# A change to a kernel

A Trainium2 kernel in raw Bass. Each change is traced through the code before it is run; then its result is given, and at the end why.

## The inputs

From the reference program:

~~~python
D_MODEL = 2048
BATCH = 1
SEQ = 256
DEPTH = 1
MLA_HEADS = 8
MLA_Q_RANK = 512
MLA_KV_RANK = 256
MLA_NOPE_DIM = 128
MLA_ROPE_DIM = 64
MLA_V_DIM = 128
MLA_QK_DIM = MLA_NOPE_DIM + MLA_ROPE_DIM
MLA_Q_BLOCK = 128
MOBA_HEADS = 8
MOBA_HEAD_DIM = 128
MOBA_BLOCK = 256
MOBA_TOPK = 3
MOBA_Q_CHUNK = 32
MLA_WIDTH = MLA_HEADS * MLA_V_DIM
MOBA_WIDTH = MOBA_HEADS * MOBA_HEAD_DIM
MIX_WIDTH = MLA_WIDTH + MOBA_WIDTH
IN_SPLITS = (MLA_Q_RANK, MLA_KV_RANK, MLA_ROPE_DIM, MOBA_WIDTH, MOBA_WIDTH, MOBA_WIDTH)
IN_PROJ_DIM = sum(IN_SPLITS)
FFN_DIM = 5632
ROPE_THETA = 10000.0
NORM_EPS = 1e-6
NEG_INF = -1e30
kernel_name = "hymba_mla_moba_macaron_block"
_drawn_inputs = setup_inputs
def setup_inputs(seed: int = 0) -> dict:
    key = jax.random.key(seed)
    ks = jax.random.split(key, 24)
    def w(k, fan_in, fan_out):
        return jax.random.normal(k, (DEPTH, fan_in, fan_out), jnp.float32) * fan_in ** -0.5
    def g(k, n):
        return 1.0 + 0.02 * jax.random.normal(k, (DEPTH, n), jnp.float32)
    return {
        "x": jax.random.normal(ks[0], (BATCH, SEQ, D_MODEL), jnp.float32),
        "ffn1_pre_g": g(ks[1], D_MODEL),
        "ffn1_w_gate": w(ks[2], D_MODEL, FFN_DIM),
        "ffn1_w_up": w(ks[3], D_MODEL, FFN_DIM),
        "ffn1_w_down": w(ks[4], FFN_DIM, D_MODEL),
        "ffn1_post_g": g(ks[5], D_MODEL),
        "mix_pre_g": g(ks[6], D_MODEL),
        "w_in": w(ks[7], D_MODEL, IN_PROJ_DIM),
        "mla_q_norm_g": g(ks[8], MLA_Q_RANK),
        "mla_kv_norm_g": g(ks[9], MLA_KV_RANK),
        "mla_w_uq": w(ks[10], MLA_Q_RANK, MLA_HEADS * MLA_QK_DIM),
        "mla_w_ukv": w(ks[11], MLA_KV_RANK, MLA_HEADS * (MLA_NOPE_DIM + MLA_V_DIM)),
        "mla_out_g": g(ks[12], MLA_WIDTH),
        "moba_out_g": g(ks[13], MOBA_WIDTH),
        "w_out": w(ks[14], MIX_WIDTH, D_MODEL),
        "mix_post_g": g(ks[15], D_MODEL),
        "ffn2_pre_g": g(ks[16], D_MODEL),
        "ffn2_w_gate": w(ks[17], D_MODEL, FFN_DIM),
        "ffn2_w_up": w(ks[18], D_MODEL, FFN_DIM),
        "ffn2_w_down": w(ks[19], FFN_DIM, D_MODEL),
        "ffn2_post_g": g(ks[20], D_MODEL),
    }
def setup_inputs(seed=0):
    import zlib
    import numpy as np
    out = dict(_drawn_inputs(seed))
    spreads = {}
    factors = {'ffn1_pre_g': 3.056,
     'ffn1_post_g': 4.423,
     'mla_q_norm_g': 6.387,
     'mla_kv_norm_g': 4.056,
     'mla_out_g': 22.667,
     'moba_out_g': 21.73,
     'mix_post_g': 10.629,
     'ffn2_pre_g': 19.875,
     'ffn2_post_g': 35.069}
    for name, (base, spread) in spreads.items():
        noise = np.random.default_rng([zlib.crc32(name.encode()), seed]).standard_normal(out[name].shape)
        drawn = base * np.exp(spread * noise) if base else spread * noise
        out[name] = __import__('jax').numpy.asarray(drawn.astype(out[name].dtype))
    for name, factor in factors.items():
        out[name] = (out[name] * factor).astype(out[name].dtype)
    return out
~~~

## The kernel

This version passes the check below. Parts that the changes do not touch are left out, as marked.

~~~python
from collections import namedtuple
from contextlib import ExitStack
import numpy as np
import concourse.bass as bass
from concourse import mybir
P = 128
TILES = 2
TOKENS = P * TILES
D = 2048
DC = D // P
FFN = 5632
FB = 256
N_FB = FFN // FB
FC = FFN // P
HEADS = 8
HD = 128
ROPE = 64
Q_RANK, KV_RANK = 512, 256
QC, KVC = Q_RANK // P, KV_RANK // P
BANK = 512
RAW = 4
PIECE = 2048
WARM = 20
ALIGN_PAD = 1920
EPS = 1e-6
MASKED = -1e30
MOBA_SCALE = float(HD) ** -0.5
MLA_SCALE = float(HD + ROPE) ** -0.5
IN_BLOCKS, UQ_BLOCKS, UKV_BLOCKS, OUT_BLOCKS = 8, 4, 4, 4
LAT = KV_RANK + ROPE
UQ_WIDTH = 2 * (HD + ROPE)
GU1 = 0
DOWN1 = GU1 + 4 * N_FB
IN = DOWN1 + FC
UQ = IN + 4 * IN_BLOCKS
UKV = UQ + UQ_BLOCKS
OUT = UKV + UKV_BLOCKS
GU2 = OUT + 4 * OUT_BLOCKS
DOWN2 = GU2 + 4 * N_FB
PIECES = DOWN2 + FC
HALF = FC // 2
B_GU1 = 0
B_IN = B_GU1 + N_FB
B_UQ = B_IN + IN_BLOCKS
B_UKV = B_UQ + UQ_BLOCKS
B_OUT = B_UKV + UKV_BLOCKS
B_GU2 = B_OUT
T_GU1 = 0
T_CQ = T_GU1 + N_FB
T_CKV = T_CQ + 1
T_QK = T_CKV + 1
T_UQ = T_QK + 4
T_UKV = T_UQ + UQ_BLOCKS
T_GU2 = T_UKV + UKV_BLOCKS
K_GU1 = T_GU1
K_QK, K_UQ, K_UKV, K_GU2 = T_QK - 1, T_UQ - 1, T_UKV - 1, T_GU2 - 1
G_Q, G_KV = 4 * DC, 4 * DC + QC
G_ROWS = 4 * DC + QC + KVC
VAR_STEPS, LAST_SUMS = 2 * (1 + 2 + 1 + 1 + 1 + 1 + 1 + OUT_BLOCKS + 1 + 1), 28
MOBA_TAB, MLA_TAB = 3 * HD // 2, 3 * ROPE // 2
(R_PRE1, R_POST1, R_PRE_MIX, R_Q, R_KV, R_MOBA, R_MLA, R_POST_MIX, R_PRE2, R_POST2) = range(10)
ALU = mybir.AluOpType
ACT = mybir.ActivationFunctionType
F32 = mybir.dt.float32
F32R = mybir.dt.float32r
BF16 = mybir.dt.bfloat16
Piece = namedtuple("Piece", "index slot fills split")
def piece(first, i=0, step=0):
    return Piece(first + step * i, first % RAW, first // RAW + (step // RAW) * i, first % 2)
def build_layer(nc, x, xT_in, stream, gains, post_gains, rope, out):
    ctx = ExitStack()
    with ctx:
        def sb(name, shape, dt=F32, stack=ctx):
            return stack.enter_context(nc.sbuf_tensor(name, shape, dt))
        def sem(name):
            return ctx.enter_context(nc.semaphore(name))
        sb("align_pad", [P, ALIGN_PAD // 4])
        rows = sb("rows", [P, TILES, D])
        raw = sb("raw", [P, RAW, PIECE])
        w_hi = sb("w_hi", [P, 2, PIECE], F32R)
        w_lo = sb("w_lo", [P, 2, PIECE], F32R)
        with ExitStack() as s:
            act_hi = sb("act_hi", [P, DC, TOKENS], F32R, s)
            act_lo = sb("act_lo", [P, DC, TOKENS], F32R, s)
# ... lines 85 to 102 left out
            silu = sb("silu", [P, TILES, FB], F32, s)
            hid = sb("hid", [P, TILES, FB], F32, s)
        with ExitStack() as s:
            sb("junk_at", [P, 2, 2, 2, TOKENS], F32, s)
            junk = sb("junk", [P, D], BF16, s)
        lat_hi = sb("lat_hi", [P, QC + KVC, TOKENS], F32R)
        lat_lo = sb("lat_lo", [P, QC + KVC, TOKENS], F32R)
        with ExitStack() as s:
            xT = sb("xT", [P, DC, TOKENS], F32, s)
        with ExitStack() as s:
            scaled = sb("scaled", [P, TILES, D], F32, s)
        with ExitStack() as s:
            lat = sb("lat", [P, TILES, Q_RANK + KV_RANK + ROPE], F32, s)
# ... lines 116 to 119 left out
        rot_a = sb("rot_a", [P, BANK])
        rot_b = sb("rot_b", [P, BANK])
        tab_r = sb("tab_r", [P, TILES, MOBA_TAB])
        gain_row = sb("gain_row", [P, D])
        ident = sb("ident", [P, P])
        mask = sb("mask", [P, 2 * P])
        gain = sb("gain", [P, G_ROWS])
# ... lines 127 to 130 left out
        rs = sb("rs", [P, 10, TILES])
        minus_half = sb("minus_half", [P, TILES])
        peak = sb("peak", [P, 2, TILES])
        shift = sb("shift", [P, 2, TILES])
        total = sb("total", [P, 2, TILES])
        rtotal = sb("rtotal", [P, 2, TILES])
        junk_mix = probs[:, 0, 0:256].bitcast(BF16)
        banks = ctx.enter_context(nc.psum_tensor("banks", [P, 8, BANK], F32))
        xT_landed = [sem(f"xT_landed{k}") for k in range(4)]
        rows_landed = [sem(f"rows_landed{t}") for t in range(TILES)]
        gains_landed = sem("gains_landed")
        tab_landed = sem("tab_landed")
        gain_row_landed = sem("gain_row_landed")
        raw_landed = [sem(f"raw_landed{s}") for s in range(RAW)]
# ... lines 145 to 148 left out
        hi_ready = sem("hi_ready")
        lo_ready = sem("lo_ready")
        hid_hi_ready = sem("hid_hi_ready")
        piece_used = sem("piece_used")
# ... lines 153 to 160 left out
        silu_ready = sem("silu_ready")
        taken = sem("taken")
        turned = sem("turned")
        kept = sem("kept")
# ... lines 165 to 169 left out
        first_landed = sem("first_landed")
        chunk_hi_ready = sem("chunk_hi_ready")
        chunk_lo_ready = sem("chunk_lo_ready")
        y_scaled = sem("y_scaled")
        last_bank_done = sem("last_bank_done")
        last_hid_ready = sem("last_hid_ready")
        last_hi_ready = sem("last_hi_ready")
# ... lines 177 to 190 left out
        def cut(t, slot, chunks, width):
            return t[:, slot, 0:chunks * width].rearrange("p (c n) -> p c n", c=chunks)
        def result(block, t):
            return banks[:, 2 * (block % 2) + t, :]
        def tile_of(t):
            return slice(t * P, (t + 1) * P)
        def quarter(k):
            return slice(k * BANK, (k + 1) * BANK)
        def down_banks(half, t):
            return ((6, 0), (2, 4))[half][t]
# ... lines 201 to 206 left out
            return act_hi[:, c, :], act_lo[:, c, :]
        def turned_chunk(turn, c):
            return xT[:, c, :] if turn == 0 else turn_at(turn, c // 4, c % 4)
        def rs_of(job, t=TILES - 1):
            return TILES * job + t + 1
        block = ctx.enter_context(nc.Block())
        @block.sync
        def _(sp):
# ... lines 215 to 217 left out
            def load(pc, width=PIECE):
                raw_free(pc)
                sp.dma_start(raw[:, pc.slot, 0:width], stream[bass.ds(pc.index, 1), :, 0:width]
                             .rearrange("o p n -> (o p) n")).then_inc(raw_landed[pc.slot], 16)
            def load_from(first, end):
                with sp.Fori(0, (end - first) // RAW) as i:
                    for n in range(RAW):
                        load(piece(first + n, i, RAW))
            def load_gain_row(n, uses):
                sp.wait_ge(y_scaled, uses)
                sp.dma_start(gain_row[:, :], post_gains[n, :].partition_broadcast(P)).then_inc(gain_row_landed, 16)
            sp.dma_start(raw[:, 0, 0:PIECE // 2], stream[0, :, 0:PIECE // 2]).then_inc(first_landed, 16)
# ... lines 230 to 235 left out
            for n in range(RAW, 2 * RAW):
                load(piece(n))
                if n - RAW < TILES:
                    sp.dma_start(rows[:, n - RAW, :], x_dram[:, n - RAW, :]).then_inc(rows_landed[n - RAW], 16)
            sp.dma_start(gain_row[:, :], post_gains[0, :].partition_broadcast(P)).then_inc(gain_row_landed, 16)
            sp.dma_start(tab[:, :, :], rope.rearrange("(t p) n -> p t n", p=P)).then_inc(tab_landed, 16)
            load_from(2 * RAW, IN + 4)
            for n in range(4, 8):
                load(piece(IN + n), 4 * LAT)
            load_from(IN + 8, IN + 12)
# ... lines 246 to 248 left out
                load(piece(UQ + n), QC * UQ_WIDTH)
            for n in range(UKV_BLOCKS):
                load(piece(UKV + n), KVC * BANK)
            load_from(OUT, GU2 + 4)
            load_gain_row(2, 4 + 2 * OUT_BLOCKS)
            load_from(GU2 + 4, PIECES)
            for t in range(TILES):
                for k in range(4):
                    sp.wait_ge(rows_ready, 24 + 4 * t + k + 1)
# ... lines 258 to 306 left out
        def _(act):
# ... lines 308 to 329 left out
            def gate(stage, b, parity):
                first, job = (B_GU1, R_PRE1) if stage == GU1 else (B_GU2, R_PRE2)
                if not (isinstance(b, int) and b == 0):
                    act.wait_ge(taken, 2 * first + 2 * b)
                for t in range(TILES):
                    nc.scalar.activation(silu[:, t, :], result(parity, t)[:, 0:FB], ACT.Silu,
                                         scale=rs[:, job, t:t + 1]).then_inc(silu_ready, 1)
            def keep_hidden(stage, b):
                first = T_GU1 if stage == GU1 else T_GU2
                act.wait_ge(turned, first + b + 1)
                nc.scalar.copy(hidT[:, bass.ds(2 * b, 2), :],
                               banks[:, 4, :].rearrange("p (c n) -> p c n", c=2)).then_inc(kept, 1)
            def gate_up(stage, turn):
# ... lines 343 to 380 left out
                gate(stage, 0, 0)
                take_high(piece(stage + 6))
                take_high(piece(stage + 7))
                keep_hidden(stage, 0)
                with act.Fori(0, (N_FB - 2) // 2) as n:
                    for e in range(2):
                        for i in range(4):
                            take_high(piece(stage + 8 + 4 * e + i, n, 8))
                            if i == 1:
                                gate(stage, 2 * n + (e + 1), (e + 1) % 2)
                        keep_hidden(stage, 2 * n + (e + 1))
            def take_high_down(pc, n):
                act.wait_ge(raw_landed[pc.slot], 16 * (pc.fills + 1))
                act.wait_ge(piece_used, pc.index - 1)
                nc.scalar.activation(w_hi[:, pc.split, :], raw[:, pc.slot, :], ACT.Copy).then_inc(hi_ready, 1)
                nc.scalar.copy(hid_split[:, pc.split, 0], hidT[:, bass.ds(2 * n, 2), :]).then_inc(hid_hi_ready, 1)
# ... lines 397 to 417 left out
            def down(gu_stage, stage):
                take_high_down(piece(stage), 0)
                take_high_down(piece(stage + 1), 1)
                gate(gu_stage, N_FB - 1, 1)
                keep_hidden(gu_stage, N_FB - 1)
                with act.Fori(0, (HALF - 2) // 4) as i:
                    for n in range(2, 6):
                        take_high_down(piece(stage + n, i, 4), 4 * i + n)
# ... lines 426 to 598 left out
        def _(dve):
            def take_low(pc, width=PIECE):
                dve.wait_ge(hi_ready, pc.index + 1)
                nc.vector.tensor_tensor(w_lo[:, pc.split, 0:width], raw[:, pc.slot, 0:width],
                                        w_hi[:, pc.split, 0:width], ALU.subtract).then_inc(lo_ready, 1)
# ... lines 604 to 613 left out
            def multiply_hidden(stage, b, parity):
# ... lines 615 to 617 left out
                for t in range(TILES):
                    dve.wait_ge(silu_ready, b * 2 + (2 * before + t + 1))
                    nc.vector.scalar_tensor_tensor(
                        out=hid[:, t, :], in0=result(parity, t)[:, FB:], scalar=rs[:, job, t:t + 1],
                        in1=silu[:, t, :], op0=ALU.mult, op1=ALU.mult).then_inc(taken, 1)
            def add_residual(job, turn, scale_last, following=None):
                def add(k, t):
                    if k == 0:
                        scale_last(t)
# ... lines 627 to 673 left out
            def gate_up(stage):
                take_low(piece(stage + 4))
                take_low(piece(stage + 5))
                dve.wait_ge(rs_ready, rs_of(R_PRE1 if stage == GU1 else R_PRE2))
                multiply_hidden(stage, 0, 0)
                take_low(piece(stage + 6))
                take_low(piece(stage + 7))
                with dve.Fori(0, (N_FB - 2) // 2) as n:
                    for e in range(2):
                        for i in range(4):
                            take_low(piece(stage + 8 + 4 * e + i, n, 8))
                            if i == 1:
                                multiply_hidden(stage, 2 * n + (e + 1), (e + 1) % 2)
            def take_low_down(pc, n, hid_base):
                dve.wait_ge(hi_ready, pc.index + 1)
                nc.vector.tensor_tensor(w_lo[:, pc.split, :], raw[:, pc.slot, :], w_hi[:, pc.split, :],
# ... lines 690 to 699 left out
            def down(gu_stage, stage, sums_before, gain_loads):
                base = DOWN1 if stage == DOWN1 else DOWN2 - FC
                take_low_down(piece(stage), 0, base)
                take_low_down(piece(stage + 1), 1, base)
                multiply_hidden(gu_stage, N_FB - 1, 1)
                with dve.Fori(0, (HALF - 2) // 4) as i:
                    for n in range(2, 6):
                        take_low_down(piece(stage + n, i, 4), 4 * i + n, base)
# ... lines 708 to 980 left out
        def _(pe):
            def three_passes(out_ap, hi, lo, rhs_hi, rhs_lo, start, stop, chain=False):
                nc.tensor.matmul(out_ap, hi, rhs_hi, start=start, stop=False, skip_group_check=chain)
                nc.tensor.matmul(out_ap, hi, rhs_lo, start=False, stop=False, skip_group_check=chain)
                return nc.tensor.matmul(out_ap, lo, rhs_hi, start=False, stop=stop, skip_group_check=chain)
# ... lines 986 to 1033 left out
                    turn(n_turn, 3)
                dense_piece(piece(at + 2), 2, blk, 0, BANK, n_turn)
                dense_piece(piece(at + 3), 3, blk, 0, BANK, n_turn)
            def turn_hidden(stage, b):
                blocks, keeps = ((B_GU1, K_GU1) if stage == GU1 else (B_GU2, K_GU2))
                if not (isinstance(b, int) and b == 0):
                    pe.wait_ge(kept, keeps + b)
                pe.wait_ge(taken, b * 2 + (2 * blocks + 2))
                for c in range(2):
                    for t in range(TILES):
# ... lines 1044 to 1046 left out
            def gate_up(stage, n_turn):
# ... lines 1048 to 1050 left out
                    dense_piece(piece(stage + 4 + i), i, blocks + 1, 1)
                    if i == 1:
                        turn_hidden(stage, 0)
                with pe.Fori(0, (N_FB - 2) // 2) as n:
                    for e in range(2):
                        for i in range(4):
                            dense_piece(piece(stage + 8 + 4 * e + i, n, 8), i, n * 2 + (blocks + 2 + e), e)
                            if i == 1:
                                turn_hidden(stage, n * 2 + (1 + e))
            def down_piece(pc, half, first=False):
                pe.wait_ge(lo_ready, pc.index + 1)
                rhs_hi, rhs_lo = cut(w_hi, pc.split, 2, D // 2), cut(w_lo, pc.split, 2, D // 2)
                for t in range(TILES):
                    b = down_banks(half, t)
                    for j in range(2):
                        hi = hid_split[:, pc.split, 0, j, tile_of(t)]
                        lo = hid_split[:, pc.split, 1, j, tile_of(t)]
                        for lhs, rhs in ((hi, rhs_hi), (hi, rhs_lo), (lo, rhs_hi)):
# ... lines 1069 to 1071 left out
                    mm.then_inc(piece_used if t else tile0_done, 1)
            def down(gu_stage, stage):
                blocks, keeps = ((B_GU1, K_GU1) if gu_stage == GU1 else (B_GU2, K_GU2))
                pe.wait_ge(taken, 2 * blocks + 2 * (N_FB - 1))
                down_piece(piece(stage), 0, True)
                turn_hidden(gu_stage, N_FB - 1)
                down_piece(piece(stage + 1), 0)
                with pe.Fori(0, (HALF - 2) // 4) as i:
                    for n in range(2, 6):
                        down_piece(piece(stage + n, i, 4), 0)
# ... lines 1082 to 1303 left out
    parts = []
# ... lines 1305 to 1308 left out
    return np.concatenate(parts, axis=1).astype(np.float32)
def lay_out_weights(w):
    stream = np.zeros((PIECES, P, PIECE), np.float32)
    def put(first, a):
        groups, cols, chunks, _, width = a.shape
        a = a.transpose(1, 0, 3, 2, 4).reshape(cols * groups, P, chunks * width)
        stream[first:first + cols * groups, :, 0:chunks * width] = a
    def cut_up(m, chunks, width):
        rows, cols = m.shape
        return m.reshape(rows // (chunks * P), chunks, P, cols // width, width).transpose(0, 3, 1, 2, 4)
    for n, gu, dn in ((1, GU1, DOWN1), (2, GU2, DOWN2)):
        gate, up = (cut_up(w[f"ffn{n}_w_{k}"][0], 4, FB) for k in ("gate", "up"))
        put(gu, np.concatenate([gate, up], axis=4))
        put(dn, cut_up(w[f"ffn{n}_w_down"][0], 2, D // 2))
    w_in = w["w_in"][0]
    rest = Q_RANK + LAT
    put(IN, cut_up(w_in[:, 0:Q_RANK], 4, BANK))
    put(IN + 4, cut_up(w_in[:, Q_RANK:rest], 4, LAT))
# ... lines 1327 to 1332 left out
def kernel(**inputs):
# ... lines 1334 to 1344 left out
        "post_gains": np.concatenate([w["ffn1_post_g"], w["mix_post_g"], w["ffn2_post_g"]]),
        "rope": rope_tables(),
    }
    nc = bacc.Bacc("TRN2", target_bir_lowering=False, num_devices=1)
    args = [nc.dram_tensor(f"in_{n}", a.shape, F32, kind="ExternalInput").ap() for n, a in arrays.items()]
    args.append(nc.dram_tensor("out_rows", (1, TOKENS, D), F32, kind="ExternalOutput").ap())
    build_layer(nc, *args)
    ins = {f"in_{n}": a for n, a in arrays.items()}
    return run_bass_kernel_spmd(nc, [ins], core_ids=[0]).results[0]["out_rows"]
~~~

## The check

Each version is built for the chip and then run in the instruction-level simulator with its race detector on. The run must end, and the outputs must be finite and agree with the reference within bounds. A version can fail by a data race, a semaphore race, a deadlock, NaN or inf, wrong values, a read of memory that it has not written, or a refusal by the build. The simulator fills memory that was never written with NaN and refuses most reads of bytes that still belong to an earlier tile. The race detector takes semaphore waits and drains, with what follows from them, as order. Queue order serves between TensorE's matmuls and transposes, except in the row-tile case below; on another engine it does not order a compute instruction's write after an earlier compute instruction's read, whatever the distance. It also counts as data races, when nothing orders them, two engines on one PSUM bank and 32-partition quadrant, reads included; two matmuls from different row tiles of one tiling mode into one bank and quadrant; and two Pool instructions in which different Q7 cores both read or both write the same 16 partitions, the cores being counted from each operand's start partition. A wait on an engine's compute instruction covers its earlier compute instructions. Most reads of SBUF or PSUM bytes last written under another tensor's name are refused, padding included.

## Change 1, to the kernel above

~~~diff
--- before.py
+++ after.py
@@ -21,7 +21,12 @@
 RAW = 4
 PIECE = 2048
 WARM = 20
+SCRATCH = 8192
 ALIGN_PAD = 1920
+UNITS = N_FB // 2
+PAIRS = 2
+W_CHUNKS = 2 * PAIRS
+OPERAND = PAIRS * BANK
 EPS = 1e-6
 MASKED = -1e30
 MOBA_SCALE = float(HD) ** -0.5
@@ -65,8 +70,29 @@
 F32R = mybir.dt.float32r
 BF16 = mybir.dt.bfloat16
 Piece = namedtuple("Piece", "index slot fills split")
+SLOT_SHIFT = (-(UNITS - 1), -(UNITS - 1), UNITS - 1, UNITS - 1)
+def fills_before(first, slot):
+    return first // RAW + SLOT_SHIFT[slot] * ((first >= DOWN1) + (first >= DOWN2))
 def piece(first, i=0, step=0):
-    return Piece(first + step * i, first % RAW, first // RAW + (step // RAW) * i, first % 2)
+    slot = first % RAW
+    return Piece(first + step * i, slot, fills_before(first, slot) + (step // RAW) * i, first % 2)
+L1, L2, L3, SUM4, L4, OP4, L5, L6 = range(8)
+UNIT_SLOT = {L1: 2, L2: 3, L3: 2, L4: 3, L5: 2, L6: 3}
+UNIT_FILL = {L1: 0, L2: 0, L3: 1, L4: 1, L5: 2, L6: 2}
+UNIT_FREE = {L1: -1, L2: 0, L3: 1, L4: 2, L5: 3, L6: 5}
+LOAD_SLOTS = (2, 3, 2, 0, 3, 1, 2, 3)
+def unit_piece(stage, u, k):
+    slot = UNIT_SLOT[k]
+    return Piece(u * 8 + (stage + k), slot, u * 3 + (fills_before(stage, slot) + 2 - 3 + UNIT_FILL[k]), slot % 2)
+def unit_fills(stage, u, slot):
+    return u + (fills_before(stage, slot) + 2 - 1)
+O_P1, O_P3, O_P7, O_P6, O_P5, O_P2, O_P4 = range(7)
+OP_SLOT = {O_P1: 0, O_P3: 1, O_P7: 0, O_P6: 1, O_P5: 0, O_P2: 1, O_P4: 0}
+A11, A21, A12, A22, S1, S2, S3, S4 = range(8)
+OP_ACT = {O_P1: A11, O_P2: A12, O_P3: S4, O_P4: A22, O_P5: S1, O_P6: S2, O_P7: S3}
+X_BANK, Y_BANK, Z_BANK = 5, 6, 7
+OP_BANK = {O_P1: X_BANK, O_P6: X_BANK, O_P5: X_BANK, O_P3: Y_BANK, O_P2: Y_BANK, O_P7: Z_BANK, O_P4: Z_BANK}
+OP_RAW = {O_P1: (0, 0), O_P3: (1, 1), O_P7: (1, 1), O_P6: (0, 0), O_P5: (0, 1), O_P2: (1, 0), O_P4: (1, 0)}
 def build_layer(nc, x, xT_in, stream, gains, post_gains, rope, out):
     ctx = ExitStack()
     with ctx:
@@ -75,6 +101,7 @@
         def sem(name):
             return ctx.enter_context(nc.semaphore(name))
         sb("align_pad", [P, ALIGN_PAD // 4])
+        op_lo = sb("op_lo", [P, 2, OPERAND], F32R)
         rows = sb("rows", [P, TILES, D])
         raw = sb("raw", [P, RAW, PIECE])
         w_hi = sb("w_hi", [P, 2, PIECE], F32R)
@@ -103,12 +130,20 @@
             silu = sb("silu", [P, TILES, FB], F32, s)
             hid = sb("hid", [P, TILES, FB], F32, s)
         with ExitStack() as s:
+            normed = sb("normed", [P, PAIRS, 8, P], F32, s)
+        with ExitStack() as s:
+            sb("part_at", [P, 2, BANK], F32, s)
+            part1 = sb("part1", [P, TILES, BANK], F32, s)
+        with ExitStack() as s:
             sb("junk_at", [P, 2, 2, 2, TOKENS], F32, s)
             junk = sb("junk", [P, D], BF16, s)
         lat_hi = sb("lat_hi", [P, QC + KVC, TOKENS], F32R)
         lat_lo = sb("lat_lo", [P, QC + KVC, TOKENS], F32R)
         with ExitStack() as s:
             xT = sb("xT", [P, DC, TOKENS], F32, s)
+        with ExitStack() as s:
+            pair_hi = sb("pair_hi", [P, PAIRS, 8, P], F32R, s)
+            pair_lo = sb("pair_lo", [P, PAIRS, 8, P], F32R, s)
         with ExitStack() as s:
             scaled = sb("scaled", [P, TILES, D], F32, s)
         with ExitStack() as s:
@@ -120,6 +155,8 @@
         rot_a = sb("rot_a", [P, BANK])
         rot_b = sb("rot_b", [P, BANK])
         tab_r = sb("tab_r", [P, TILES, MOBA_TAB])
+        with ExitStack() as s:
+            op_hi = sb("op_hi", [P, 2, OPERAND], F32R, s)
         gain_row = sb("gain_row", [P, D])
         ident = sb("ident", [P, P])
         mask = sb("mask", [P, 2 * P])
@@ -134,6 +171,8 @@
         shift = sb("shift", [P, 2, TILES])
         total = sb("total", [P, 2, TILES])
         rtotal = sb("rtotal", [P, 2, TILES])
+        part0 = sb("part0", [P, TILES, BANK])
+        rs_rows = part0[:, 0, 0:TOKENS].rearrange("p (t n) -> p t n", t=TILES)
         junk_mix = probs[:, 0, 0:256].bitcast(BF16)
         banks = ctx.enter_context(nc.psum_tensor("banks", [P, 8, BANK], F32))
         xT_landed = [sem(f"xT_landed{k}") for k in range(4)]
@@ -170,6 +209,18 @@
         first_landed = sem("first_landed")
         chunk_hi_ready = sem("chunk_hi_ready")
         chunk_lo_ready = sem("chunk_lo_ready")
+        op_hi_ready = sem("op_hi_ready")
+        op_lo_ready = sem("op_lo_ready")
+        op_used = sem("op_used")
+        sum_ready = sem("sum_ready")
+        part_kept = sem("part_kept")
+        parts_joined = sem("parts_joined")
+        block_mixed = sem("block_mixed")
+        rs_spread = sem("rs_spread")
+        rs_turned = sem("rs_turned")
+        norm_step = sem("norm_step")
+        pair_hi_ready = sem("pair_hi_ready")
+        pair_ready = sem("pair_ready")
         y_scaled = sem("y_scaled")
         last_bank_done = sem("last_bank_done")
         last_hid_ready = sem("last_hid_ready")
@@ -207,6 +258,13 @@
             return act_hi[:, c, :], act_lo[:, c, :]
         def turned_chunk(turn, c):
             return xT[:, c, :] if turn == 0 else turn_at(turn, c // 4, c % 4)
+        def op_raw(op):
+            slot, half = OP_RAW[op]
+            return raw[:, slot, half * OPERAND:(half + 1) * OPERAND]
+        def ffn(stage):
+            return 0 if stage == GU1 else 1
+        def per_unit(stage, u, count, n):
+            return u * count + (ffn(stage) * count * (UNITS - 1) - count + n)
         def rs_of(job, t=TILES - 1):
             return TILES * job + t + 1
         block = ctx.enter_context(nc.Block())
@@ -223,6 +281,16 @@
                 with sp.Fori(0, (end - first) // RAW) as i:
                     for n in range(RAW):
                         load(piece(first + n, i, RAW))
+            def load_units(stage):
+                for n in range(4):
+                    load(piece(stage + 8 + n))
+                with sp.Fori(0, UNITS - 1) as i:
+                    for n in range(8):
+                        at = i * 8 + (stage + 12 + n)
+                        load(Piece(at, LOAD_SLOTS[n], 0, 0))
+            def load_row_late(n, stage):
+                sp.wait_ge(piece_used, stage)
+                sp.dma_start(gain_row[:, :], post_gains[n, :].partition_broadcast(P)).then_inc(gain_row_landed, 16)
             def load_gain_row(n, uses):
                 sp.wait_ge(y_scaled, uses)
                 sp.dma_start(gain_row[:, :], post_gains[n, :].partition_broadcast(P)).then_inc(gain_row_landed, 16)
@@ -237,9 +305,11 @@
                 load(piece(n))
                 if n - RAW < TILES:
                     sp.dma_start(rows[:, n - RAW, :], x_dram[:, n - RAW, :]).then_inc(rows_landed[n - RAW], 16)
-            sp.dma_start(gain_row[:, :], post_gains[0, :].partition_broadcast(P)).then_inc(gain_row_landed, 16)
             sp.dma_start(tab[:, :, :], rope.rearrange("(t p) n -> p t n", p=P)).then_inc(tab_landed, 16)
-            load_from(2 * RAW, IN + 4)
+            load_units(GU1)
+            load_from(DOWN1 + 4, DOWN1 + 12)
+            load_row_late(0, DOWN1)
+            load_from(DOWN1 + 12, IN + 4)
             for n in range(4, 8):
                 load(piece(IN + n), 4 * LAT)
             load_from(IN + 8, IN + 12)
@@ -249,9 +319,11 @@
                 load(piece(UQ + n), QC * UQ_WIDTH)
             for n in range(UKV_BLOCKS):
                 load(piece(UKV + n), KVC * BANK)
-            load_from(OUT, GU2 + 4)
-            load_gain_row(2, 4 + 2 * OUT_BLOCKS)
-            load_from(GU2 + 4, PIECES)
+            load_from(OUT, GU2 + 8)
+            load_units(GU2)
+            load_from(DOWN2 + 4, DOWN2 + 12)
+            load_row_late(2, DOWN2)
+            load_from(DOWN2 + 12, PIECES)
             for t in range(TILES):
                 for k in range(4):
                     sp.wait_ge(rows_ready, 24 + 4 * t + k + 1)
@@ -334,9 +406,77 @@
                 for t in range(TILES):
                     nc.scalar.activation(silu[:, t, :], result(parity, t)[:, 0:FB], ACT.Silu,
                                          scale=rs[:, job, t:t + 1]).then_inc(silu_ready, 1)
-            def keep_hidden(stage, b):
+            def take_high_in(stage, u, k):
+                pc = unit_piece(stage, u, k)
+                act.wait_ge(raw_landed[pc.slot], 16 * (pc.fills + 1))
+                act.wait_ge(piece_used, u * 8 + (stage + UNIT_FREE[k]))
+                nc.scalar.activation(w_hi[:, pc.split, :], raw[:, pc.slot, :], ACT.Copy).then_inc(hi_ready, 1)
+            def operand_high(stage, u, op):
+                later = not (isinstance(u, int) and u == 1)
+                if op == O_P1:
+                    act.wait_ge(raw_landed[0], 16 * (unit_fills(stage, u, 0) + 1))
+                    if later:
+                        act.wait_ge(piece_used, u * 8 + (stage - 8 + OP4 + 1))
+                elif op == O_P3:
+                    act.wait_ge(raw_landed[1], 16 * (unit_fills(stage, u, 1) + 1))
+                    if later:
+                        act.wait_ge(piece_used, u * 8 + (stage - 8 + SUM4 + 1))
+                elif op == O_P7:
+                    act.wait_ge(sum_ready, per_unit(stage, u, 3, 1))
+                    act.wait_ge(op_used, per_unit(stage, u, 5, 1))
+                elif op == O_P6:
+                    act.wait_ge(sum_ready, per_unit(stage, u, 3, 3))
+                    act.wait_ge(op_used, per_unit(stage, u, 5, 2))
+                elif op == O_P5:
+                    act.wait_ge(sum_ready, per_unit(stage, u, 3, 2))
+                    act.wait_ge(op_used, per_unit(stage, u, 5, 3))
+                elif op == O_P2:
+                    act.wait_ge(op_used, per_unit(stage, u, 5, 4))
+                else:
+                    act.wait_ge(lo_ready, u * 8 + (stage + SUM4 + 1))
+                    act.wait_ge(op_used, per_unit(stage, u, 5, 5))
+                nc.scalar.activation(op_hi[:, OP_SLOT[op], :], op_raw(op), ACT.Copy)\
+                  .then_inc(hi_ready if op in (O_P2, O_P4) else op_hi_ready, 1)
+            def keep_part(stage, u, to, bank, used, n):
+                if n == 0 and not (isinstance(u, int) and u == 1):
+                    act.wait_ge(taken, u * 4 + 2 * (B_GU1 if stage == GU1 else B_GU2))
+                act.wait_ge(op_used, per_unit(stage, u, 5, used + 1))
+                nc.scalar.copy(to, banks[:, bank, :]).then_inc(part_kept, 1)
+            def gate_mixed(stage, order, part, mixes):
+                act.wait_ge(taken, order * 2 + 2 * (B_GU1 if stage == GU1 else B_GU2))
+                for t in range(TILES):
+                    act.wait_ge(block_mixed, mixes + t)
+                    nc.scalar.activation(silu[:, t, :], part[:, t, 0:FB], ACT.Silu).then_inc(silu_ready, 1)
+            def unit(stage, u, last=False):
+                if isinstance(u, int) and u == 1:
+                    act.wait_ge(piece_used, stage + 8)
+                    gate(stage, 1, 1)
+                else:
+                    gate_mixed(stage, u * 2 - 1, part0, per_unit(stage, u - 1, 4, 3))
+                operand_high(stage, u, O_P7)
+                keep_part(stage, u, part0[:, 0, :], X_BANK, O_P1, 0)
+                operand_high(stage, u, O_P6)
+                take_high_in(stage, u, L2)
+                keep_hidden(stage, 1 if isinstance(u, int) and u == 1 else u * 2 - 2, u * 2 - 1)
+                keep_part(stage, u, part1[:, 1, :], Z_BANK, O_P7, 1)
+                operand_high(stage, u, O_P5)
+                keep_part(stage, u, part0[:, 1, :], X_BANK, O_P6, 2)
+                take_high_in(stage, u, L3)
+                operand_high(stage, u, O_P2)
+                keep_part(stage, u, part1[:, 0, :], X_BANK, O_P5, 3)
+                take_high_in(stage, u, L4)
+                operand_high(stage, u, O_P4)
+                take_high_in(stage, u, L5)
+                gate_mixed(stage, u * 2, part1, per_unit(stage, u, 4, 1))
+                take_high_in(stage, u, L6)
+                keep_hidden(stage, u * 2 + 1, u * 2)
+                if not last:
+                    operand_high(stage, u + 1, O_P1)
+                    operand_high(stage, u + 1, O_P3)
+                    take_high_in(stage, u + 1, L1)
+            def keep_hidden(stage, b, order):
                 first = T_GU1 if stage == GU1 else T_GU2
-                act.wait_ge(turned, first + b + 1)
+                act.wait_ge(turned, order + (first + 1))
                 nc.scalar.copy(hidT[:, bass.ds(2 * b, 2), :],
                                banks[:, 4, :].rearrange("p (c n) -> p c n", c=2)).then_inc(kept, 1)
             def gate_up(stage, turn):
@@ -381,14 +521,16 @@
                 gate(stage, 0, 0)
                 take_high(piece(stage + 6))
                 take_high(piece(stage + 7))
-                keep_hidden(stage, 0)
-                with act.Fori(0, (N_FB - 2) // 2) as n:
-                    for e in range(2):
-                        for i in range(4):
-                            take_high(piece(stage + 8 + 4 * e + i, n, 8))
-                            if i == 1:
-                                gate(stage, 2 * n + (e + 1), (e + 1) % 2)
-                        keep_hidden(stage, 2 * n + (e + 1))
+                keep_hidden(stage, 0, 0)
+                act.wait_ge(norm_step, 5 * ffn(stage) + 5)
+                nc.scalar.copy(pair_hi[:, :, :, :], normed[:, :, :, :]).then_inc(pair_hi_ready, 1)
+                operand_high(stage, 1, O_P1)
+                operand_high(stage, 1, O_P3)
+                take_high_in(stage, 1, L1)
+                unit(stage, 1)
+                with act.Fori(0, UNITS - 3) as n:
+                    unit(stage, n + 2)
+                unit(stage, UNITS - 1, True)
             def take_high_down(pc, n):
                 act.wait_ge(raw_landed[pc.slot], 16 * (pc.fills + 1))
                 act.wait_ge(piece_used, pc.index - 1)
@@ -418,8 +560,8 @@
             def down(gu_stage, stage):
                 take_high_down(piece(stage), 0)
                 take_high_down(piece(stage + 1), 1)
-                gate(gu_stage, N_FB - 1, 1)
-                keep_hidden(gu_stage, N_FB - 1)
+                gate_mixed(gu_stage, N_FB - 1, part0, per_unit(gu_stage, UNITS - 1, 4, 3))
+                keep_hidden(gu_stage, N_FB - 2, N_FB - 1)
                 with act.Fori(0, (HALF - 2) // 4) as i:
                     for n in range(2, 6):
                         take_high_down(piece(stage + n, i, 4), 4 * i + n)
@@ -620,6 +762,109 @@
                     nc.vector.scalar_tensor_tensor(
                         out=hid[:, t, :], in0=result(parity, t)[:, FB:], scalar=rs[:, job, t:t + 1],
                         in1=silu[:, t, :], op0=ALU.mult, op1=ALU.mult).then_inc(taken, 1)
+            def take_low_in(stage, u, k):
+                pc = unit_piece(stage, u, k)
+                dve.wait_ge(hi_ready, pc.index + 1)
+                nc.vector.tensor_tensor(w_lo[:, pc.split, :], raw[:, pc.slot, :], w_hi[:, pc.split, :], ALU.subtract)\
+                  .then_inc(lo_ready, 1)
+            def operand_low(stage, u, op):
+                if op == O_P2:
+                    dve.wait_ge(hi_ready, u * 8 + (stage + SUM4 + 1))
+                elif op == O_P4:
+                    dve.wait_ge(hi_ready, u * 8 + (stage + OP4 + 1))
+                else:
+                    dve.wait_ge(op_hi_ready, per_unit(stage, u, 5, op + 1))
+                slot = OP_SLOT[op]
+                nc.vector.tensor_tensor(op_lo[:, slot, :], op_raw(op), op_hi[:, slot, :], ALU.subtract)\
+                  .then_inc(lo_ready if op == O_P4 else op_lo_ready, 1)
+            def first_sums(stage, u):
+                nc.vector.tensor_tensor(op_raw(O_P7), op_raw(O_P3), op_raw(O_P5), ALU.subtract).then_inc(sum_ready, 1)
+                nc.vector.tensor_tensor(op_raw(O_P5), op_raw(O_P5), op_raw(O_P1), ALU.subtract).then_inc(sum_ready, 1)
+                dve.wait_ge(sum_ready, per_unit(stage, u, 3, 2))
+                nc.vector.tensor_tensor(op_raw(O_P6), op_raw(O_P1), op_raw(O_P7), ALU.add).then_inc(sum_ready, 1)
+            def last_sum(stage, u):
+                dve.wait_ge(sum_ready, per_unit(stage, u, 3, 3))
+                nc.vector.tensor_tensor(op_raw(O_P4), op_raw(O_P2), op_raw(O_P6), ALU.subtract).then_inc(lo_ready, 1)
+            def join_part(part, t, other):
+                nc.vector.tensor_tensor(part[:, t, :], part[:, t, :], other, ALU.add).then_inc(parts_joined, 1)
+            def mix_block(stage, u, part, bank, used, joined):
+                job = R_PRE1 if stage == GU1 else R_PRE2
+                dve.wait_ge(piece_used, u * 8 + (stage + used + 1))
+                dve.wait_ge(parts_joined, per_unit(stage, u, 4, joined))
+                for t in range(TILES):
+                    nc.vector.scalar_tensor_tensor(
+                        out=part[:, t, :], in0=banks[:, bank + t, :], scalar=rs[:, job, t:t + 1],
+                        in1=part[:, t, :], op0=ALU.mult, op1=ALU.add).then_inc(block_mixed, 1)
+            def multiply_mixed(stage, order, part, mixes):
+                turns, before = (T_GU1, 0) if stage == GU1 else (T_GU2, N_FB)
+                dve.wait_ge(turned, order + turns)
+                for t in range(TILES):
+                    dve.wait_ge(block_mixed, mixes + t)
+                    dve.wait_ge(silu_ready, order * 2 + (2 * before + t + 1))
+                    nc.vector.tensor_tensor(hid[:, t, :], part[:, t, FB:], silu[:, t, :], ALU.mult).then_inc(taken, 1)
+            def unit(stage, u, last=False):
+                if isinstance(u, int) and u == 1:
+                    multiply_hidden(stage, 1, 1)
+                else:
+                    mix_block(stage, u - 1, part0, 0, L6, 4)
+                    multiply_mixed(stage, u * 2 - 1, part0, per_unit(stage, u - 1, 4, 3))
+                operand_low(stage, u, O_P7)
+                operand_low(stage, u, O_P6)
+                take_low_in(stage, u, L2)
+                operand_low(stage, u, O_P5)
+                take_low_in(stage, u, L3)
+                operand_low(stage, u, O_P2)
+                last_sum(stage, u)
+                dve.wait_ge(part_kept, per_unit(stage, u, 4, 4))
+                join_part(part1, 1, part1[:, 0, :])
+                dve.wait_ge(op_used, per_unit(stage, u, 5, O_P3 + 1))
+                join_part(part1, 0, banks[:, Y_BANK, :])
+                take_low_in(stage, u, L4)
+                operand_low(stage, u, O_P4)
+                mix_block(stage, u, part1, 2, L3, 2)
+                dve.wait_ge(piece_used, u * 8 + (stage + SUM4 + 1))
+                join_part(part0, 0, banks[:, Y_BANK, :])
+                multiply_mixed(stage, u * 2, part1, per_unit(stage, u, 4, 1))
+                take_low_in(stage, u, L5)
+                take_low_in(stage, u, L6)
+                dve.wait_ge(piece_used, u * 8 + (stage + OP4 + 1))
+                join_part(part0, 1, banks[:, Z_BANK, :])
+                if not last:
+                    operand_low(stage, u + 1, O_P1)
+                    operand_low(stage, u + 1, O_P3)
+                    first_sums(stage, u + 1)
+                    take_low_in(stage, u + 1, L1)
+            def spread_rs(stage):
+                job = R_PRE1 if stage == GU1 else R_PRE2
+                for t in range(TILES):
+                    ins = nc.vector.tensor_scalar(rs_rows[:, t, :], ident[:, :], 0.0, rs[:, job, t:t + 1],
+                                                  ALU.mult, ALU.add)
+                ins.then_inc(rs_spread, 1)
+                first = act_hi[:, 0:W_CHUNKS, :].rearrange("p (a k) n -> p a (k n)", a=PAIRS)
+                rest = act_lo[:, 0:W_CHUNKS, :].rearrange("p (a k) n -> p a (k n)", a=PAIRS)
+                to = normed[:, :, 0:4, :].rearrange("p a o n -> p a (o n)")
+                nc.vector.tensor_tensor(to, first, rest, ALU.add).then_inc(norm_step, 1)
+            def norm_pairs(stage):
+                def at(op):
+                    return normed[:, :, op, :]
+                dve.wait_ge(rs_turned, ffn(stage) + 1)
+                dve.wait_ge(norm_step, 5 * ffn(stage) + 1)
+                for a in range(PAIRS):
+                    both = normed[:, a, 0:4, :].rearrange("p (k t) n -> p k (t n)", k=2)
+                    row = banks[:, X_BANK, 0:TOKENS].unsqueeze(1).to_broadcast([P, 2, TOKENS])
+                    ins = nc.vector.tensor_tensor(both, both, row, ALU.mult)
+                ins.then_inc(norm_step, 1)
+                dve.wait_ge(norm_step, 5 * ffn(stage) + 2)
+                nc.vector.tensor_tensor(at(S3), at(A11), at(A21), ALU.subtract)
+                nc.vector.tensor_tensor(at(S1), at(A21), at(A22), ALU.add).then_inc(norm_step, 1)
+                dve.wait_ge(norm_step, 5 * ffn(stage) + 3)
+                nc.vector.tensor_tensor(at(S2), at(S1), at(A11), ALU.subtract).then_inc(norm_step, 1)
+                dve.wait_ge(norm_step, 5 * ffn(stage) + 4)
+                nc.vector.tensor_tensor(at(S4), at(A12), at(S2), ALU.subtract).then_inc(norm_step, 1)
+            def split_pairs(stage):
+                dve.wait_ge(pair_hi_ready, ffn(stage) + 1)
+                nc.vector.tensor_tensor(pair_lo[:, :, :, :], normed[:, :, :, :], pair_hi[:, :, :, :], ALU.subtract)\
+                  .then_inc(pair_ready, 1)
             def add_residual(job, turn, scale_last, following=None):
                 def add(k, t):
                     if k == 0:
@@ -676,14 +921,19 @@
                 take_low(piece(stage + 5))
                 dve.wait_ge(rs_ready, rs_of(R_PRE1 if stage == GU1 else R_PRE2))
                 multiply_hidden(stage, 0, 0)
+                spread_rs(stage)
                 take_low(piece(stage + 6))
+                norm_pairs(stage)
                 take_low(piece(stage + 7))
-                with dve.Fori(0, (N_FB - 2) // 2) as n:
-                    for e in range(2):
-                        for i in range(4):
-                            take_low(piece(stage + 8 + 4 * e + i, n, 8))
-                            if i == 1:
-                                multiply_hidden(stage, 2 * n + (e + 1), (e + 1) % 2)
+                split_pairs(stage)
+                operand_low(stage, 1, O_P1)
+                operand_low(stage, 1, O_P3)
+                first_sums(stage, 1)
+                take_low_in(stage, 1, L1)
+                unit(stage, 1)
+                with dve.Fori(0, UNITS - 3) as n:
+                    unit(stage, n + 2)
+                unit(stage, UNITS - 1, True)
             def take_low_down(pc, n, hid_base):
                 dve.wait_ge(hi_ready, pc.index + 1)
                 nc.vector.tensor_tensor(w_lo[:, pc.split, :], raw[:, pc.slot, :], w_hi[:, pc.split, :],
@@ -700,8 +950,9 @@
             def down(gu_stage, stage, sums_before, gain_loads):
                 base = DOWN1 if stage == DOWN1 else DOWN2 - FC
                 take_low_down(piece(stage), 0, base)
+                mix_block(gu_stage, UNITS - 1, part0, 0, L6, 4)
                 take_low_down(piece(stage + 1), 1, base)
-                multiply_hidden(gu_stage, N_FB - 1, 1)
+                multiply_mixed(gu_stage, N_FB - 1, part0, per_unit(gu_stage, UNITS - 1, 4, 3))
                 with dve.Fori(0, (HALF - 2) // 4) as i:
                     for n in range(2, 6):
                         take_low_down(piece(stage + n, i, 4), 4 * i + n, base)
@@ -1034,10 +1285,80 @@
                     turn(n_turn, 3)
                 dense_piece(piece(at + 2), 2, blk, 0, BANK, n_turn)
                 dense_piece(piece(at + 3), 3, blk, 0, BANK, n_turn)
+            def unit_dense(stage, u, k):
+                pc = unit_piece(stage, u, k)
+                first = isinstance(u, int) and u == 1
+                blocks = B_GU1 if stage == GU1 else B_GU2
+                bank, i = (2, k + 1) if k <= L3 else (0, (L4, L5, L6).index(k) + 1)
+                pe.wait_ge(lo_ready, pc.index + 1)
+                if k == L1 and first:
+                    pe.wait_ge(taken, 2 * blocks + 4)
+                elif k == L1:
+                    pe.wait_ge(block_mixed, per_unit(stage, u - 1, 4, 2))
+                elif k == L4 and not first:
+                    pe.wait_ge(block_mixed, per_unit(stage, u - 1, 4, 4))
+                rhs_hi, rhs_lo = cut(w_hi, pc.split, 4, BANK), cut(w_lo, pc.split, 4, BANK)
+                for j in range(4):
+                    c = 4 * i + j
+                    for t in range(TILES):
+                        mm = three_passes(banks[:, bank + t, :], act_hi[:, c, tile_of(t)], act_lo[:, c, tile_of(t)],
+                                          rhs_hi[:, j, :], rhs_lo[:, j, :], start=(c == W_CHUNKS), stop=(c == DC - 1))
+                mm.then_inc(piece_used, 1)
+            def product(stage, u, op):
+                first = isinstance(u, int) and u == 1
+                if op == O_P4:
+                    pe.wait_ge(lo_ready, u * 8 + (stage + OP4 + 1))
+                else:
+                    pe.wait_ge(op_lo_ready, per_unit(stage, u, 6, op + 1))
+                if op == O_P1 and first:
+                    pe.wait_ge(pair_ready, ffn(stage) + 1)
+                elif op == O_P1:
+                    pe.wait_ge(part_kept, per_unit(stage, u - 1, 4, 4))
+                elif op == O_P3 and not first:
+                    pe.wait_ge(parts_joined, per_unit(stage, u - 1, 4, 3))
+                elif op == O_P7 and not first:
+                    pe.wait_ge(parts_joined, per_unit(stage, u - 1, 4, 4))
+                elif op == O_P6:
+                    pe.wait_ge(part_kept, per_unit(stage, u, 4, 1))
+                elif op == O_P5:
+                    pe.wait_ge(part_kept, per_unit(stage, u, 4, 3))
+                elif op == O_P2:
+                    pe.wait_ge(parts_joined, per_unit(stage, u, 4, 2))
+                elif op == O_P4:
+                    pe.wait_ge(part_kept, per_unit(stage, u, 4, 2))
+                slot, a = OP_SLOT[op], OP_ACT[op]
+                fresh = op in (O_P1, O_P3, O_P2, O_P7)
+                for n in range(PAIRS):
+                    mm = three_passes(banks[:, OP_BANK[op], :], pair_hi[:, n, a, :], pair_lo[:, n, a, :],
+                                      op_hi[:, slot, quarter(n)], op_lo[:, slot, quarter(n)],
+                                      start=fresh and n == 0, stop=n == PAIRS - 1, chain=True)
+                mm.then_inc(piece_used if op in (O_P2, O_P4) else op_used, 1)
+            def unit(stage, u):
+                product(stage, u, O_P1)
+                product(stage, u, O_P3)
+                unit_dense(stage, u, L1)
+                turn_hidden(stage, u * 2 - 1)
+                product(stage, u, O_P7)
+                product(stage, u, O_P6)
+                unit_dense(stage, u, L2)
+                product(stage, u, O_P5)
+                unit_dense(stage, u, L3)
+                product(stage, u, O_P2)
+                unit_dense(stage, u, L4)
+                turn_hidden(stage, u * 2)
+                product(stage, u, O_P4)
+                unit_dense(stage, u, L5)
+                unit_dense(stage, u, L6)
+            def turn_rs(stage):
+                pe.wait_ge(rs_spread, ffn(stage) + 1)
+                for t in range(TILES):
+                    mm = nc.tensor.matmul(banks[:, X_BANK, tile_of(t)], rs_rows[:, t, :], ident[:, :],
+                                          start=True, stop=True)
+                mm.then_inc(rs_turned, 1)
             def turn_hidden(stage, b):
                 blocks, keeps = ((B_GU1, K_GU1) if stage == GU1 else (B_GU2, K_GU2))
                 if not (isinstance(b, int) and b == 0):
-                    pe.wait_ge(kept, keeps + b)
+                    pe.wait_ge(kept, b + keeps)
                 pe.wait_ge(taken, b * 2 + (2 * blocks + 2))
                 for c in range(2):
                     for t in range(TILES):
@@ -1051,17 +1372,18 @@
                     dense_piece(piece(stage + 4 + i), i, blocks + 1, 1)
                     if i == 1:
                         turn_hidden(stage, 0)
-                with pe.Fori(0, (N_FB - 2) // 2) as n:
-                    for e in range(2):
-                        for i in range(4):
-                            dense_piece(piece(stage + 8 + 4 * e + i, n, 8), i, n * 2 + (blocks + 2 + e), e)
-                            if i == 1:
-                                turn_hidden(stage, n * 2 + (1 + e))
-            def down_piece(pc, half, first=False):
+                        turn_rs(stage)
+                unit(stage, 1)
+                with pe.Fori(0, UNITS - 3) as n:
+                    unit(stage, n + 2)
+                unit(stage, UNITS - 1)
+            def down_piece(pc, half, first=False, mixes=None):
                 pe.wait_ge(lo_ready, pc.index + 1)
                 rhs_hi, rhs_lo = cut(w_hi, pc.split, 2, D // 2), cut(w_lo, pc.split, 2, D // 2)
                 for t in range(TILES):
                     b = down_banks(half, t)
+                    if t and mixes is not None:
+                        pe.wait_ge(block_mixed, mixes)
                     for j in range(2):
                         hi = hid_split[:, pc.split, 0, j, tile_of(t)]
                         lo = hid_split[:, pc.split, 1, j, tile_of(t)]
@@ -1072,10 +1394,10 @@
                     mm.then_inc(piece_used if t else tile0_done, 1)
             def down(gu_stage, stage):
                 blocks, keeps = ((B_GU1, K_GU1) if gu_stage == GU1 else (B_GU2, K_GU2))
-                pe.wait_ge(taken, 2 * blocks + 2 * (N_FB - 1))
-                down_piece(piece(stage), 0, True)
+                pe.wait_ge(parts_joined, per_unit(gu_stage, UNITS - 1, 4, 4))
+                down_piece(piece(stage), 0, True, per_unit(gu_stage, UNITS - 1, 4, 4))
+                down_piece(piece(stage + 1), 0)
                 turn_hidden(gu_stage, N_FB - 1)
-                down_piece(piece(stage + 1), 0)
                 with pe.Fori(0, (HALF - 2) // 4) as i:
                     for n in range(2, 6):
                         down_piece(piece(stage + n, i, 4), 0)
@@ -1318,8 +1640,27 @@
         return m.reshape(rows // (chunks * P), chunks, P, cols // width, width).transpose(0, 3, 1, 2, 4)
     for n, gu, dn in ((1, GU1, DOWN1), (2, GU2, DOWN2)):
         gate, up = (cut_up(w[f"ffn{n}_w_{k}"][0], 4, FB) for k in ("gate", "up"))
-        put(gu, np.concatenate([gate, up], axis=4))
+        both = np.concatenate([gate, up], axis=4)
+        put(gu, both[:, 0:2])
         put(dn, cut_up(w[f"ffn{n}_w_down"][0], 2, D // 2))
+        first = stream[dn:dn + 4].copy()
+        blocks = both.transpose(1, 0, 2, 3, 4).reshape(N_FB, DC, P, BANK)
+        def side_by_side(parts):
+            return np.concatenate(parts, axis=1)
+        def plain(b, i):
+            return side_by_side([blocks[b, 4 * i + j] for j in range(4)])
+        def paired(u, k):
+            return side_by_side([blocks[2 * u + e, 2 * a + k] for e in range(2) for a in range(PAIRS)])
+        def loaded_ahead(u):
+            if u < UNITS:
+                return paired(u, 0), paired(u, 1), plain(2 * u + 1, 1), plain(2 * u + 1, 2)
+            return tuple(first)
+        stream[gu + 8:gu + 12] = loaded_ahead(1)
+        for u in range(1, UNITS):
+            first_w, second_w, first_l, second_l = loaded_ahead(u + 1)
+            stream[gu + 4 + 8 * u:gu + 12 + 8 * u] = (
+                plain(2 * u + 1, 3), plain(2 * u, 1), plain(2 * u, 2), first_w, plain(2 * u, 3), second_w,
+                first_l, second_l)
     w_in = w["w_in"][0]
     rest = Q_RANK + LAT
     put(IN, cut_up(w_in[:, 0:Q_RANK], 4, BANK))
@@ -1345,7 +1686,7 @@
         "post_gains": np.concatenate([w["ffn1_post_g"], w["mix_post_g"], w["ffn2_post_g"]]),
         "rope": rope_tables(),
     }
-    nc = bacc.Bacc("TRN2", target_bir_lowering=False, num_devices=1)
+    nc = bacc.Bacc("TRN2", target_bir_lowering=False, num_devices=1, dynamic_dma_scratch_size=SCRATCH)
     args = [nc.dram_tensor(f"in_{n}", a.shape, F32, kind="ExternalInput").ap() for n, a in arrays.items()]
     args.append(nc.dram_tensor("out_rows", (1, TOKENS, D), F32, kind="ExternalOutput").ap())
     build_layer(nc, *args)
~~~

### Trace

1. Hunks in order, without judgement.
 - Constants: DMA scratch 8192, `UNITS` = 11, `PAIRS` = 2, `OPERAND` = 1024. Slot and fill tables for `raw`, operand slots, banks X=5, Y=6, Z=7.
 - Buffers: `op_lo` (8 KiB), `normed`/`part1` in the reused region near `silu`/`hid`, `pair_hi`/`pair_lo` over `xT`, `op_hi` over `gain_row`, `part0` (4 KiB) with the view `rs_rows`. Twelve new semaphores.
 - SP: `load_units`, `load_row_late`.
 - ACT: `take_high_in`, `operand_high`, `keep_part`, `gate_mixed`, `unit`.
 - DVE: `operand_low`, `first_sums`, `last_sum`, `join_part`, `mix_block`, `multiply_mixed`, `spread_rs`, `norm_pairs`, `split_pairs`.
 - PE: `product`, `unit_dense`, `turn_rs`, new `down` order.
 - Host: stream reordered; builder scratch argument.

2. Algebra. Chunk 2a+k, tokens (t n), gives the order A11, A21, A12, A22 in `normed`. `paired(u, k)` puts B11, B12 in slot 0 and B21, B22 in slot 1. `first_sums` makes T3 = B22−B12 at (1,1), T1 = B12−B11 at (0,1), T2 = B11+T3 at (0,0); `last_sum` makes B21−T2 at (1,0), the negated T4. X holds P1, then P1+P6, then P1+P6+P5. Z holds P7, then P7+P4. The joins give C11 = P1+P2, C21 = P1+P6+P7+P4, C12 = P1+P6+P5+P3, C22 = P1+P6+P5+P7. This is the Winograd form, signs right. The plain part gets `rs` in `mix_block`, and the paired part got it through `turn_rs`.

3. Do the counts line up? `piece_used` per unit: L1, L2, L3, P2, L4, P4, L5, L6, eight. For u=1 these are pieces 8 to 15; for u=10, 80 to 87; then `DOWN1` = 88. ACT's `hi_ready` order is L1, L2, L3, P2, L4, P4, L5, L6, and DVE's `lo_ready` is the same with `last_sum` as the fourth. `op_used` is five, `op_lo_ready` six. These agree.

4. Slots. `load_units` loads pieces 8 to 11 into slots 0 to 3, then eight per trip into 2,3,2,0,3,1,2,3. At u=1 slot 2 has had two fills, and L1's `fills` is 3−1+0 = 2. At `DOWN1` slot 0 has 2+10 = 12 fills and `fills_before` gives 22−10 = 12; slot 2 has 32 and gives 22+10. Stream rows 84 to 91 hold L3, L4, L5, down 0, L6, down 1, 2, 3, matching. `raw_free` is left out and its wait is not guessed at.

5. Block order. Turn 1 is block 1; turn 2u is block 2u+1; turn 2u−1 for u≥2 is block 2u−2. At the end, turn 20 is block 21 and turn 21 is block 20, as `keep_hidden(gu_stage, N_FB - 2, N_FB - 1)` says. `down` reads block 20 only at n=20. No cycle is seen: PE's first down piece waits for the last `mix_block`, which DVE issues after `take_low_down` of that piece and which waits for `piece_used` 88 already due.

6. PSUM. Y and Z are rewritten after `parts_joined`, X after `part_kept`; `down` waits for the fourth join before banks 6 and 7, and for `block_mixed` before banks 0 and 1. By the Trainium skill's PSUM page, `first_mm` clears bits over the whole bank of the written quadrants. P6, P5 and P4 start without it in a bank whose bits P1 or P7 set, with no other group inside, so they add.

7. `op_hi` is 2·1024·4 = 8192 bytes, exactly `gain_row`. The late load waits for `piece_used` ≥ 88, after the last product, and rewrites it under its own name before use. That closes.

8. Same-engine rewrites on DVE. The check does not take DVE queue order as ordering a write after an earlier read. Trace u=1 from `gate_up`:
 - `operand_low(stage, 1, O_P3)` waits `op_hi_ready` ≥ 2, reads `op_raw(O_P3)`, which is `raw[:, 1, 1024:2048]`, and increments `op_lo_ready`.
 - `first_sums` then issues at once `nc.vector.tensor_tensor(op_raw(O_P7), op_raw(O_P3), op_raw(O_P5), ALU.subtract)`. `OP_RAW[O_P7]` is (1, 1), the same bytes.
 Does any wait lie between the two? The first `dve.wait_ge` in `first_sums` is on `sum_ready` ≥ 2, after two writes. The earlier wait, on ACT's high half of P3, depends on ACT only and does not cover DVE's low half. Nothing orders the read before the write.

9. The second sum writes `op_raw(O_P5)` at (0, 1), `raw[:, 0, 1024:2048]`, which the first sum reads. There is no wait between them either. The third sum is covered: `sum_ready` ≥ 2 stands before it and covers the earlier `operand_low(O_P1)`.

10. `last_sum` writes `op_raw(O_P4)`, (1, 0), just after `operand_low(O_P2)` read (1, 0). Its wait is `sum_ready` of 3, met long before and saying nothing about that low half. The same pattern again: `join_part(part1, 1, part1[:, 0, :])` reads `part1[:, 0, :]` and `join_part(part1, 0, ...)` writes it, with only a wait on PE's `op_used` for P3 between, which predates the first join.

11. Could ACT or PE supply the order indirectly? For step 8 no wait stands between the instructions at all. The Trainium skill's VectorE page describes a start-to-start DRAIN gap after each DVE op but says it is not a data-visibility fence, and the detector counts waits and explicit drains. The code has no explicit drain here.

12. Weighing: the algebra, counts, slots and banks hold. The DVE rewrites of `raw` in `first_sums` are met first, at u=1 of the first feed-forward part, on every schedule, and recur each unit. The forecast is a data race reported on SBUF; values themselves would likely be right.

Verdict before the run: it fails with a data race (chance of passing: 14 in 100).

### Result

The version passed the check. It also gave the right result on a Trainium2 chip.

## Why change 1 passed

A near version failed with a data race:

~~~text
PsumBankConflict: PSUM bank conflict (core 0): PE WRITE(banks) and the earlier Activation READ(banks) both use PSUM bank 2, partitions 0-31, and nothing orders them: the earlier instruction is Activation instruction #39 and engine PE is only synchronized with Activation instructions through #33.
Prior Instruction I-783 : ACT Activation wait:S[taken]>=2 out=[dt.float32@silu_set:[[512, 128], [1, 256]]] in=[dt.float32@banks_set+1024:[[4096, 128], [1, 256]], 0, dt.float32@rs_set:[[20, 128], [1, 1]], 0] func=ActivationFunctionType.Silu  update:S[silu_ready]++1
[cut]
~~~

From that version to this one:

~~~diff
--- before.py
+++ after.py
@@ -450,4 +450,5 @@
             def unit(stage, u, last=False):
                 if isinstance(u, int) and u == 1:
+                    act.wait_ge(piece_used, stage + 8)
                     gate(stage, 1, 1)
                 else:
~~~

The place where it could most easily have broken is the ACT read of block 1 in `unit(stage, 1)`. `gate(stage, 1, 1)` reads banks 2 and 3, and its own wait, on `taken` of at least 2 in the first stage, only frees `silu`. It says nothing about PE having finished block 1, whose last piece is `stage + 7`.

The ACT wait just before is weaker. `take_high_in(stage, 1, L1)` has `UNIT_FREE` −1 and waits for `piece_used` of `stage + 7`, so seven pieces. The added `act.wait_ge(piece_used, stage + 8)` covers the eighth.

The near version lacks only that line. Its message names the Silu instruction I-783 with `wait:S[taken]>=2`, reading `banks_set+1024`, which is bank 2, against a PE write to bank 2. The PE instruction is not named, but L1's wait already puts the pieces up to `stage + 6` before the Silu, which leaves the last dense piece, `stage + 7`, among block 1's writes. The next bank 2 write, L1 of `unit_dense`, waits for `taken` of `2 * blocks + 4`, which follows the Silu through `silu_ready`.

The rule that one bank and quadrant must not be touched unordered by two engines comes from the message, and the PSUM page agrees. In the old loop the gate came after two more `take_high` calls; their wait is not printed, but likely gave the same cover.

The trace in hindsight. Step 8 decided the forecast, helped by steps 9 and 10. The lines are as quoted: no wait stands between `operand_low(stage, 1, O_P3)` and the write of `op_raw(O_P7)`. The step assumed that the detector must report this Vector write after an earlier Vector read. The run did not, although the stated check says queue order does not serve there. The result and that statement seem to disagree; in the printed code this write is in place: its own instruction also reads `op_raw(O_P3)`, the same bytes. The passing version still has these pairs, and those of steps 9 and 10, so they are not faults that this check reports.

No step visited the real risk. Step 6 listed PE's rewrites of the banks, but not ACT's first read of bank 2 in `gate(stage, 1, 1)`. Comparing the `stage + 7` of L1's wait with the eight pieces of blocks 0 and 1 would have shown why `act.wait_ge(piece_used, stage + 8)` is there. The counts rechecked in steps 3 to 5 and 7 hold.

To carry over. When a removed loop issued an engine's PSUM read after waits for later pieces, recount which piece the new last wait before that read covers, and require it to reach the final matmul into that bank.
